# A change to a kernel

A Trainium2 kernel in Tile for eight cores. Each change is traced through the code before it is run; then its result is given, and at the end why.

## The inputs

From the reference program:

~~~python
D_MODEL = 1024
BATCH = 1
SEQ = 1024
DEPTH = 1
CHUNK = 64
Q_BLOCK = 128
HEAD_DIM_RWKV = 64
RWKV_DIM = D_MODEL // 2
RWKV_HEADS = RWKV_DIM // HEAD_DIM_RWKV
DECAY_LORA = 64
ICLR_LORA = 64
GATE_LORA = 160
GN_EPS = 64e-5
MLA_HEADS = D_MODEL // 128
Q_LORA = 384
KV_LORA = 256
QK_NOPE = 64
QK_ROPE = 32
V_HEAD = 64
QK_HEAD = QK_NOPE + QK_ROPE
ROPE_THETA = 10000.0
D_FF = 2752
LN_EPS = 1e-5
RMS_EPS = 1e-6
ALPHA = (2.0 * DEPTH) ** 0.25
BETA = (8.0 * DEPTH) ** -0.25
SHIFT_COLS = 3 * RWKV_DIM + DECAY_LORA + ICLR_LORA + GATE_LORA
MLA_COLS = Q_LORA + KV_LORA + QK_ROPE
IN_COLS = SHIFT_COLS + MLA_COLS + 2 * D_MODEL
kernel_name = "hybrid_rwkv7_mla_macaron_deepnorm"
_first_inputs = setup_float32
~~~

The reference program's inputs, by name, type and shape, before any split over the cores:

~~~text
x: bfloat16 [1, 1024, 1024]
ffn1_w1: bfloat16 [1, 1024, 2752]
ffn1_w3: bfloat16 [1, 1024, 2752]
ffn1_w2: bfloat16 [1, 2752, 1024]
ln1_g: bfloat16 [1, 1024]
ln1_b: bfloat16 [1, 1024]
w_in: bfloat16 [1, 1024, 4544]
mu_shift: bfloat16 [1, 1824]
w0: bfloat16 [1, 512]
w_decay_up: bfloat16 [1, 64, 512]
a0: bfloat16 [1, 512]
w_iclr_up: bfloat16 [1, 64, 512]
w_gate_up: bfloat16 [1, 160, 512]
k_k: bfloat16 [1, 512]
k_a: bfloat16 [1, 512]
r_k: bfloat16 [1, 8, 64]
gn_g: bfloat16 [1, 512]
gn_b: bfloat16 [1, 512]
q_norm_g: bfloat16 [1, 384]
w_q_up: bfloat16 [1, 384, 768]
kv_norm_g: bfloat16 [1, 256]
w_kv_up: bfloat16 [1, 256, 1024]
w_up_rwkv: bfloat16 [1, 512, 1024]
w_up_mla: bfloat16 [1, 512, 1024]
w_o: bfloat16 [1, 1024, 1024]
ln2_g: bfloat16 [1, 1024]
ln2_b: bfloat16 [1, 1024]
ffn2_w1: bfloat16 [1, 1024, 2752]
ffn2_w3: bfloat16 [1, 1024, 2752]
ffn2_w2: bfloat16 [1, 2752, 1024]
ln3_g: bfloat16 [1, 1024]
ln3_b: bfloat16 [1, 1024]
~~~

## The kernel

This version passes the check below. Parts that the changes do not touch are left out, as marked.

~~~python
import numpy as np
import ml_dtypes
import concourse.bass as bass
from concourse import mybir
from concourse.replica_groups import get_hbm_peer
from concourse.libnrt import PhysicalAddress, logical_to_physical_core_id, get_dma_mask_from_physical
BF = mybir.dt.bfloat16
F32 = mybir.dt.float32
AF = mybir.ActivationFunctionType
OP = mybir.AluOpType
AX = mybir.AxisListType
POOL = mybir.EngineType.Pool
G8 = [list(range(8))]
D = 1024
FF = 2752
FH = FF // 2
ALPHA = 2.0 ** 0.25
SHIFT = 1824
MLA0 = 1824
GATE0 = 2496
EM05 = float(np.exp(-0.5))
SCALE = 96.0 ** -0.5
WBUFS = 9
def input_shard_spec():
    return {
        "x": (None, ("core_a", "core_b"), None),
        "ffn1_w1": (None, None, "hbm"),
        "ffn1_w3": (None, None, "hbm"),
        "ffn1_w2": (None, "hbm", None),
    }
# ... lines 31 to 36 left out
    def put(name, a):
        a = np.asarray(a, np.float32)
        cols[name] = (sum(p.shape[1] for p in parts), a.shape[1])
        parts.append(a)
# ... lines 41 to 63 left out
def _core_table():
    inv = 10000.0 ** (-np.arange(0, 32, 2, dtype=np.float32) / 32)
    ang = np.arange(1024, dtype=np.float32)[:, None] * inv[None, :].astype(np.float32)
    t = np.zeros((8, 128, 40), np.float32)
    t[:, :, 0:16] = np.cos(ang).reshape(8, 128, 16)
    t[:, :, 16:32] = np.sin(ang).reshape(8, 128, 16)
    for c in range(1, 8):
        t[c, :, 32 + c - 1] = 1.0
    return t
def kernel(tc, ins, outs):
    nc = tc.nc
    V, S, T, P = nc.vector, nc.scalar, nc.tensor, nc.gpsimd
# ... lines 76 to 83 left out
    I = {k: (ins[k][0] if ins[k].shape[0] == 1 else ins[k]) for k in ins}
# ... lines 85 to 89 left out
    ):
        def slot():
            return wp.tile([128, 4096], BF, name="wchunk", tag="w")
        gate = [None, 0]
        loads = []
        def after(a, b, kind):
            tc.add_manual_dep(a.ins, b.ins.name, mybir.DependencyInfo(kind, mybir.DependencyReason.DATA), reason="order")
        def pin(a, b):
            after(a, b, mybir.DependencyClass.NoSync)
        def dma(out, in_):
            d = nc.sync.dma_start(out=out, in_=in_)
            if gate[0] is not None:
                after(d, gate[0], mybir.DependencyClass.Sync)
                gate[0] = None
            if gate[1]:
                if len(loads) >= gate[1]:
                    after(d, loads[-gate[1]], mybir.DependencyClass.Sync)
                loads.append(d)
        def load(t, o, src, nk, ncol):
            v = t[:, o:o + nk * ncol].rearrange("p (k f) -> p k f", k=nk)
            dma(v, src)
            return v
        def chunk(src, nk, ncol):
            return load(slot(), 0, src, nk, ncol)
        def psum(dt=F32, n=512):
            return pp.tile([128, n], dt, name="psA", tag="a", bufs=3)
        def psm(dt=F32, n=512):
            return pp.tile([128, n], dt, name="psM", tag="m", bufs=2)
        def pst_(dt=F32, n=512):
            return pp.tile([128, n], dt, name="psT", tag="t", bufs=2)
        def psg(dt=F32, n=512):
            return pp.tile([128, n], dt, name="psG", tag="g", bufs=1)
        def flat(t):
            return t[:].rearrange("p j t -> p (j t)")
        xo = sb.tile([128, D], BF, name="xo", tag="q0")
        xp = sb.tile([128, D], BF, name="xp", tag="q1")
        ident_t = sb.tile([128, 128], BF, name="ident_t")
        nc.sync.dma_start(out=xo[:], in_=I["x"][bass.ds(par_ * 128, 128), :])
        S.dma_start(out=ident_t[:], in_=id_d[:, :])
        nc.sync.dma_start(out=xp[:], in_=I["x"][bass.ds(128 - par_ * 128, 128), :])
        ident = ident_t[:]
# ... lines 131 to 140 left out
        cst = sb.tile([128, cst_np.shape[1]], BF, name="cst")
        nc.sync.dma_start(out=cst[:], in_=cst_d[:, :])
        def C(name):
            a, w = ccol[name]
            return cst[:, a:a + w]
        prow = sb.tile([64, 128], BF, name="prow")
        V.memset(prow[:], 0.0)
        mu = I["mu_shift"]
        P.dma_start(out=prow[0:14, :], in_=mu[0:1792].rearrange("(r f) -> r f", f=128))
        P.dma_start(out=prow[14:15, 0:32], in_=mu[1792:1824].rearrange("(r f) -> r f", r=1))
# ... lines 151 to 160 left out
        brow = sb.tile([4, 2, 128], BF, name="brow", tag="r2")
        ind4 = sb.tile([4, 512], BF, name="ind4", tag="W")
        P.dma_start(out=ind4[:], in_=ind_d[:, :])
        P.dma_start(out=brow[:, 0, :], in_=I["w0"].rearrange("(r f) -> r f", r=4))
        P.dma_start(out=brow[:, 1, :], in_=I["a0"].rearrange("(r f) -> r f", r=4))
        ctab = sb.tile([128, 40], F32, name="ctab")
        P.dma_start(out=ctab[:], in_=core_d[bass.ds(pid_p, 1), :, :].rearrange("o p f -> (o p) f"))
# ... lines 168 to 175 left out
        def load_ln(n):
            for s in ("g", "b"):
                t = sb.tile([128, D], BF, name="lnp_" + s)
                dma(t[:], I["%s_%s" % (n, s)].partition_broadcast(128))
                lnp[n + s] = t
# ... lines 181 to 188 left out
        def rsqrt(out, in_, w, eps):
            t = wk.tile([128, 8], F32, name="rs_t")
            V.tensor_scalar(t[:, 0:w], in_, 1.0, eps, OP.mult, OP.add)
            P.tensor_tensor(out, t[:, 0:w], nh1[:].to_broadcast([128, w]), OP.pow)
        epsg = sb.tile([128, 1], F32, name="epsg")
        P.memset(epsg[:], 64e-5)
        c8l2 = sb.tile([128, 1], F32, name="c8l2")
        P.memset(c8l2[:], 8.0 * float(np.log(2.0)))
        nh1 = sb.tile([128, 1], F32, name="nh1")
        P.memset(nh1[:], -0.5)
        def layer_norm(u, n, eps, out, tail=None):
            st = wk.tile([128, 2, 6], F32, name="ln_st")
            for c in range(2):
                V.bn_stats(st[:, c, :], u[:, c * 512:(c + 1) * 512])
            ag = wk.tile([128, 2], F32, name="ln_ag")
            V.bn_aggr(ag[:], st[:].rearrange("p a b -> p (a b)"))
            rs = wk.tile([128, 1], F32, name="ln_rs")
# ... lines 206 to 217 left out
        xT = sb.tile([128, 8, 256], BF, name="xT", tag="t4")
# ... lines 219 to 223 left out
        hT = sb.tile([128, 11, 256], BF, name="ffn1_hT", tag="t7")
        j0 = 0
        for a, b, nco in f1:
            for c0 in range(0, nco, 256):
# ... lines 228 to 236 left out
                si = wk.tile([128, 512], F32, name="ffn_si", tag="si", bufs=3)
# ... lines 238 to 241 left out
        def ffn1_out(t0, last=True):
            po = [psm(), psm()] if last else [psum(), psum()]
            for j in range(11):
                m = 96 if j == 10 else 128
                for h in range(2):
                    T.matmul(po[h][:], lhsT=hT[0:m, j, t0:t0 + 128], rhs=w2c[j // 4][0:m, j % 4, h * 512:(h + 1) * 512],
                             start=(j == 0), stop=(last and j == 10))
            return po
        pq = ffn1_out(128)
        pbf = sb.tile([128, D], BF, name="pbf", tag="q2")
        S.copy(pbf[:, 0:512], pq[0][:])
        V.tensor_copy(pbf[:, 512:1024], pq[1][:])
        prx = sb.tile([128, D], BF, name="prx", tag="q3")
# ... lines 255 to 261 left out
        prm = sb.tile([128, 64], F32, name="prm")
# ... lines 263 to 265 left out
        def pv(name, i):
            r, n = prm_rows[name]
            return prm[:, r + i:r + i + 1]
        omu = sb.tile([128, 15], F32, name="omu")
        V.tensor_scalar(omu[:], prm[:, 0:15], -1.0, 1.0, OP.mult, OP.add)
        der = sb.tile([128, 8], F32, name="der")
# ... lines 272 to 274 left out
        rmask = sb.tile([128, 4, 128], BF, name="rmask", tag="tk")
# ... lines 276 to 279 left out
        u = sb.tile([128, D], F32, name="u")
# ... lines 281 to 286 left out
        wC = load(s1, 0, win[:, :, 1536:1824], 8, 288)
# ... lines 288 to 293 left out
        h1 = sb.tile([128, D], F32, name="h1")
        h1b = sb.tile([128, D], BF, name="h1b")
        h1l = sb.tile([128, D], BF, name="h1l", tag="m0")
        hT1 = sb.tile([128, 8, 129], BF, name="hT1")
        lT1 = sb.tile([128, 8, 128], BF, name="lT1", tag="m1")
        def tail(c, sl):
            S.copy(h1b[:, sl], h1[:, sl])
# ... lines 301 to 314 left out
        halo = sb.tile([128, 8], BF, name="halo")
        V.tensor_copy(halo[:], hT1[:, :, 128])
        halos = sb.tile([128, 8, 8], BF, name="halos")
# ... lines 318 to 321 left out
        hsel = sb.tile([128, 8, 8], F32, name="hsel")
        V.tensor_tensor(hsel[:], halos[:], ctab[:, 32:40].unsqueeze(2).to_broadcast([128, 8, 8]), OP.mult)
        hs1 = sb.tile([128, 8], F32, name="hs1")
# ... lines 325 to 330 left out
        wgu = s3[:, 2048:3072].rearrange("p (k f) -> p k f", k=2)
# ... lines 332 to 339 left out
        load_ln("ln2")
        def proj(w, c0, m, dst):
            for k in range(8):
                T.matmul(dst, lhsT=w[:, k, c0:c0 + m], rhs=hT1[:, k, :], start=(k == 0), stop=(k == 7))
        def shift_a(src, m, mrow):
            t = wk.tile([128, 128], F32, name="sh_t", bufs=2)
            S.activation(t[0:m, :], src[:, 1:129], AF.Identity, scale=omu[0:m, mrow:mrow + 1])
            return t
        def shift(dst, src, m, mrow):
            t = shift_a(src, m, mrow)
            V.scalar_tensor_tensor(dst, src[:, 0:128], prm[0:m, mrow:mrow + 1], t[0:m, :], OP.mult, OP.add)
        def ft(name, dt=F32):
            if name in ("gT", "bg", "RB", "eN"):
                return sb.tile([128, 4, 128], dt, name=name)
            if dt is BF:
                return sb.tile([128, 4, 128], dt, name="b_" + name, tag="b1", bufs=11)
            return sb.tile([128, 4, 128], dt, name="f_" + name, tag="f2", bufs=4)
        def bc(name):
            r, n = prm_rows[name]
            return prm[:, r:r + n].unsqueeze(2).to_broadcast([128, n, 128])
        def proj2(n, jj):
            pr = psm()
            for j in range(2):
                proj(wrkv[n], (2 * jj + j) * 128, 128, pr[:, j * 129:(j + 1) * 129])
            return pr
        def shift2(t, pr, jj, row):
            for j in range(2):
                shift(t[:, 2 * jj + j, :], pr[:, j * 129:(j + 1) * 129], 128, row + 2 * jj + j)
        def merge(main, *sides):
            for _ in main:
                for side, n in sides:
                    for _ in range(n):
                        next(side, 0)
        def drain(g):
            for _ in g:
                pass
        idb = ident.unsqueeze(1).to_broadcast([128, 4, 128])
        elb = None
        E = mybir.EngineType
        msg = sb.tile([128, 8, 192], BF, name="msg")
        lo = sb.tile([128, 3, 128], F32, name="lo")
        lob = sb.tile([128, 3, 128], BF, name="lob")
        sg = sb.tile([128, 2, 128], BF, name="sg")
        eL = sb.tile([128, 4, 129], F32, name="eL")
        Cz = sb.tile([128, 4, 2, 128], BF, name="Cz")
        Rz = sb.tile([128, 4, 2, 128], BF, name="Rz")
# ... lines 386 to 391 left out
        warm = wk.tile([128, 1], F32, name="warm")
        S.activation(warm[:], nh1[:], AF.Exp)
        with tc.manual_schedule(engines={E.PE, E.DVE, E.Activation, E.Pool}):
            pw, pa_ = psum(), psum()
# ... lines 396 to 425 left out
            latf = sb.tile([128, 5, 128], BF, name="lath", tag="g0")
            latl = sb.tile([128, 5, 128], BF, name="latl", tag="g1")
            lsq = sb.tile([128, 5, 128], BF, name="lsq", tag="g2")
            plA, plB = pst_(), pst_()
            pl = [plA[:, j * 128:(j + 1) * 128] for j in range(4)] + [plB[:, 0:128]]
            def lat(s, src, js):
                for j in js:
                    w, c = (wA, j * 128) if j < 4 else (wB, 0)
                    for k in range(8):
                        T.matmul(pl[j], lhsT=w[:, k, c:c + 128], rhs=src[:, k, :], start=False, stop=False, skip_group_check=True)
                if 4 in js:
                    for k in range(8):
                        T.matmul(plB[:, 128:160], lhsT=src[:, k, :], rhs=wB[:, k, 128:160], start=False, stop=False,
                                 skip_group_check=True)
# ... lines 440 to 445 left out
            lat(0, hi, (3, 4))
            rn = ft("rn")
            V.tensor_scalar(flat(rn), pn[:], 1e-24, None, OP.max)
            S.activation(flat(rn), flat(rn), AF.Ln, scale=65536.0)
            S.activation(flat(rn), flat(rn), AF.Exp, scale=-0.5, bias=c8l2[:])
            lat(1, lT1[:], (0, 1, 2, 3))
            T.matmul(plA[:], lhsT=C("zero"), rhs=cst[:, 0:512], start=False, stop=True)
# ... lines 453 to 455 left out
            V.tensor_tensor(flat(fk), flat(fk), flat(kf), OP.add)
            V.tensor_tensor(flat(kh), flat(fk), flat(eN), OP.mult)
            V.tensor_tensor(flat(kk), flat(kk), flat(rn), OP.mult)
            bh, ab = ft("bh", BF), ft("ab")
            for par in range(2):
                ps_ = slice(par * 64, par * 64 + 64)
                V.tensor_tensor(Cz[ps_, :, par, :], kk[ps_], eL[ps_, :, 0:128], OP.mult)
            V.scalar_tensor_tensor(flat(ab), flat(ta), 1.0, flat(kk), OP.add, OP.mult)
            V.scalar_tensor_tensor(flat(bh), flat(ab), 0.5, flat(eN), OP.mult, OP.mult)
            lat(1, lT1[:], (4,))
            T.matmul(plB[:], lhsT=C("zero"), rhs=cst[:, 0:512], start=False, stop=True)
            ng0 = prm_rows["q_norm_g"][0]
            def lat_out(j):
                g = prm[:, ng0 + j:ng0 + j + 1]
                S.activation(latf[:, j, :], pl[j], AF.Identity, scale=g)
                S.activation(lsq[:, j, :], pl[j], AF.Square)
                V.scalar_tensor_tensor(latl[:, j, :], pl[j], g, latf[:, j, :], OP.mult, OP.subtract)
            for j in range(3):
                g = prm[:, ng0 + j:ng0 + j + 1]
                S.activation(latf[:, j, :], pl[j], AF.Identity, scale=g)
                S.activation(lsq[:, j, :], pl[j], AF.Square)
            vf = ft("p_v", BF)
            raw = wk.tile([128, 4, 129], BF, name="sh_0", tag="si", bufs=3)
            t1 = wk.tile([128, 4, 128], F32, name="sh_1", tag="si", bufs=3)
            t2 = wk.tile([128, 4, 128], F32, name="sh_2", tag="si", bufs=3)
            for jj in range(2):
                pr = proj2("v", jj)
                S.copy(raw[:, 2 * jj:2 * jj + 2, :], pr[:, 0:258].rearrange("p (j t) -> p j t", j=2))
            AA = sb.tile([128, 2, 8, 128], BF, name="AA", tag="u")
            ATc, ALc = AA[:, 0], AA[:, 1]
            ATr = sb.tile([128, 8, 128], BF, name="ATr")
            AKc = sb.tile([128, 8, 128], BF, name="AKc", tag="t4")
            AKr = sb.tile([128, 8, 128], BF, name="AKr", tag="m0")
            def heads(p, lh, z, g, swap=False):
                for i in range(4):
                    h = 4 * g + i
                    a, b = lh[:, h // 2, :], z[:, h // 2, h % 2, :]
                    T.matmul(p[:, i * 128:(i + 1) * 128], lhsT=b if swap else a, rhs=a if swap else b, start=True, stop=True)
            def masked(dst, p, mask, g):
                V.tensor_tensor(dst[:, 4 * g:4 * g + 4, :], p[:].rearrange("p (h t) -> p h t", h=4),
                                C(mask).unsqueeze(1).to_broadcast([128, 4, 128]), OP.mult)
            def masked_slow(dst, p, mask, g):
                dv = dst[:, 4 * g:4 * g + 4, :]
                S.copy(dv, p[:].rearrange("p (h t) -> p h t", h=4))
                P.tensor_tensor(dv, dv, C(mask).unsqueeze(1).to_broadcast([128, 4, 128]), OP.mult)
            lv = {}
            def level(l, g, eng):
                t = sb.tile([128, 4, 128], BF, name="lv%d_%d" % (l, g))
                eng.tensor_tensor(t[:], ATc[:, 4 * g:4 * g + 4, :], C("lv%d" % l).unsqueeze(1).to_broadcast([128, 4, 128]), OP.mult)
                lv[l, g] = t
# ... lines 506 to 514 left out
            for g in range(2):
                masked(ATc, pt_[g], "masksu", g)
                level(0, g, V)
                Dt[g] = wk.tile([128, 4, 128], BF, name="Dt%d" % g, bufs=1)
                V.tensor_tensor(Dt[g][:], lv[0, g][:], idb, OP.add)
            masked(ALc, pal, "masksl", 0)
            for g in range(2):
                Dm[g] = wk.tile([128, 4, 128], BF, name="Dm%d" % g, bufs=1)
                p = psum(BF, 1024)
                for i in range(4):
                    T.transpose(p[:, i * 128:(i + 1) * 128], Dt[g][:, i, :], ident)
                S.copy(flat(Dm[g]), p[:, 0:512])
                if g == 0:
                    pal = psum()
                    heads(pal, bh, Cz, 1, True)
            masked(ALc, pal, "masksl", 1)
            P.tensor_tensor(t1[:], raw[:, :, 1:129], omu[:, 8:12].unsqueeze(2).to_broadcast([128, 4, 128]), OP.mult)
            P.tensor_tensor(t2[:], raw[:, :, 0:128], prm[:, 8:12].unsqueeze(2).to_broadcast([128, 4, 128]), OP.mult)
            P.tensor_tensor(flat(vf), flat(t1), flat(t2), OP.add)
            def half(ap, l, odd):
                return ap.rearrange("p (n two b) -> p n two b", two=2, b=1 << l)[:, :, odd, :]
            zt = [wk.tile([128, 2, 256], BF, name="Z%d" % g, bufs=1) for g in range(2)]
            ut = [wk.tile([128, 2, 256], BF, name="Y%d" % g, bufs=1) for g in range(2)]
            def product(g, l, mat, rhs, mask, odd, dst):
                p = psum()
                for i in range(4):
                    T.matmul(p[:, i * 64:(i + 1) * 64], lhsT=mat[:, 4 * g + i, :], rhs=half(rhs[g][:, i, :], l, odd),
                             start=True, stop=True)
                mk = half(C(mask), l, odd).unsqueeze(1).to_broadcast([128, 4, 64 >> l, 1 << l])
                V.tensor_tensor(dst[g][:, l % 2, :].rearrange("p (h n b) -> p h n b", h=4, b=1 << l),
                                p[:, 0:256].rearrange("p (h n b) -> p h n b", h=4, b=1 << l), mk, OP.mult)
            def grow(g, l, mat, d, z, odd):
                p = psum()
                T.matmul(p[:, 0:256], lhsT=ident, rhs=half(flat(d[g]), l, odd), start=True, stop=False)
                for i in range(4):
                    T.matmul(p[:, i * 64:(i + 1) * 64], lhsT=mat[g][:, i, :], rhs=z[g][:, l % 2, i * 64:(i + 1) * 64],
                             start=False, stop=(i == 3))
                S.copy(half(flat(d[g]), l, odd), p[:, 0:256].rearrange("p (n b) -> p n b", b=1 << l))
            def inverse():
                for l in range(1, 6):
# ... lines 555 to 557 left out
                    for g in range(2):
                        product(g, l, ALc, Dt, "lu%d" % l, 1, ut)
                    yield
                    if l < 5:
# ... lines 562 to 567 left out
            X = sb.tile([128, 8, 128], BF, name="X", tag="r2")
            tok = {}
            def token_major(n, src):
                ptt = psm(BF, 1024)
                for j in range(4):
                    T.transpose(ptt[:, j * 128:(j + 1) * 128], src[:, j, :], ident)
                t = sb.tile([128, 512], BF, name="tok_" + n, tag="tk" if n == "k" else "tok_" + n)
                S.copy(t[:], ptt[:, 0:512])
                tok[n] = t
# ... lines 577 to 615 left out
            snd = sb.tile([128, 8, 448], BF, name="snd", tag="t7")
            rcv = sb.tile([128, 8, 448], BF, name="rcv")
            rms = sb.tile([128, 2], F32, name="rms")
            rst = sb.tile([128, 2], F32, name="rst")
            def mla():
# ... lines 621 to 624 left out
                lat_out(3)
                lat_out(4)
                yield
                qpe = sb.tile([128, 9, 32], F32, name="qpe", tag="g3")
                V.tensor_copy(qpe[:, 8, :], plB[:, 128:160])
                pk = pst_()
                for j in range(3):
                    T.matmul(pk[:, 64:65], lhsT=lsq[:, j, :], rhs=C("ones")[:, 0:1], start=(j == 0), stop=(j == 2))
                for j in range(2):
                    T.matmul(pk[:, 65:66], lhsT=lsq[:, 3 + j, :], rhs=C("ones")[:, 0:1], start=(j == 0), stop=(j == 1))
                V.tensor_scalar(rms[:, 0:1], pk[:, 64:65], 1.0 / 384, 1e-6, OP.mult, OP.add)
                V.tensor_scalar(rms[:, 1:2], pk[:, 65:66], 1.0 / 256, 1e-6, OP.mult, OP.add)
                P.tensor_tensor(rst[:], rms[:], nh1[:].to_broadcast([128, 2]), OP.pow)
                yield
                for g in range(2):
# ... lines 640 to 647 left out
                    pqv = pqh[:, 0:384].rearrange("p (h f) -> p h f", h=4)
                    S.activation(snd[:, hs, 0:64], pqv[:, :, 0:64], AF.Identity, scale=rst[:, 0:1])
                    V.scalar_tensor_tensor(snd[:, hs, 96:160], pqv[:, :, 0:64], rst[:, 0:1], snd[:, hs, 0:64], OP.mult, OP.subtract)
                    S.activation(qpe[:, hs, :], pqv[:, :, 64:96], AF.Identity, scale=rst[:, 0:1])
                    yield
                rt = sb.tile([128, 4, 9, 16], F32, name="rt", tag="r3")
# ... lines 654 to 660 left out
                for g in range(2):
# ... lines 662 to 669 left out
                    pkvv = pkv[:].rearrange("p (h f) -> p h f", h=4)
                    S.activation(snd[:, hs, 192:256], pkvv[:, :, 0:64], AF.Identity, scale=rst[:, 1:2])
                    V.scalar_tensor_tensor(snd[:, hs, 288:352], pkvv[:, :, 0:64], rst[:, 1:2], snd[:, hs, 192:256], OP.mult,
                                           OP.subtract)
                    S.activation(snd[:, hs, 384:448], pkvv[:, :, 64:128], AF.Identity, scale=rst[:, 1:2])
                    yield
                rp = sb.tile([128, 9, 32], F32, name="rp", tag="g2")
# ... lines 677 to 691 left out
            def receptance():
                for g in range(2):
                    p = psm()
                    heads(p, bh, Rz, g)
                    masked(ATr, p, "maskiu", g)
                    yield
                for g in range(2):
                    p = psm()
                    heads(p, kh, Rz, g)
                    masked_slow(AKr, p, "maskiu", g)
                    yield
            W = sb.tile([128, 8, 128], BF, name="W", tag="W")
            def solve():
                xs, ys = [None, None], [None, None]
                for g in range(2):
                    px = psm()
                    xs[g] = wk.tile([128, 4, 128], BF, name="Z%d" % g, bufs=1)
                    for i in range(4):
                        T.matmul(px[:, i * 128:(i + 1) * 128], lhsT=Dt[g][:, i, :], rhs=X[:, 4 * g + i, :], start=True, stop=True)
                    (S.copy if g == 0 else V.tensor_copy)(flat(xs[g]), px[:])
                yield
                for g in range(2):
                    py = psm()
                    for i in range(4):
                        T.matmul(py[:, i * 128:(i + 1) * 128], lhsT=lv[6, g][:, i, :], rhs=xs[g][:, i, :], start=True, stop=True)
                    ys[g] = wk.tile([128, 4, 128], BF, name="Y%d" % g, bufs=1)
                    (S.copy if g == 0 else V.tensor_copy)(flat(ys[g]), py[:])
                yield
                for g in range(2):
                    pw2 = psm()
                    T.matmul(pw2[:], lhsT=ident, rhs=flat(xs[g]), start=True, stop=False)
                    for i in range(4):
                        T.matmul(pw2[:, i * 128:(i + 1) * 128], lhsT=Dt[g][:, i, :], rhs=ys[g][:, i, :], start=False, stop=(i == 3))
                    (S.copy if g == 0 else V.tensor_copy)(W[:, 4 * g:4 * g + 4].rearrange("p h f -> p (h f)"), pw2[:])
                yield
            tg = sb.tile([128, 16, 128], BF, name="tg")
            def gate_tiles():
                for q in range(4):
                    p = psg()
                    for j in range(4):
                        for k in range(8):
                            T.matmul(p[:, j * 128:(j + 1) * 128], lhsT=wG[q][:, k, j * 128:(j + 1) * 128], rhs=hi[:, k, :],
                                     start=(k == 0), stop=(k == 7))
                        if j < 3:
                            yield
                    S.activation(tg[:, 4 * q:4 * q + 4, :].rearrange("p j t -> p (j t)"), p[:], AF.Tanh, scale=0.5)
                    yield
            g_gate = gate_tiles()
            drain(g_mla)
            merge(solve(), (g_gate, 1))
            pm = psm()
            for h in range(8):
                j, par = h // 2, h % 2
                o = pm[par * 64:par * 64 + 64, j * 128:(j + 1) * 128]
                hc = slice(h * 64, h * 64 + 64)
                T.matmul(o[:, 0:64], lhsT=W[:, h, 0:64], rhs=tok["b"][:, hc], start=True, stop=False)
                T.matmul(o[:, 0:64], lhsT=ident[:, par * 64:par * 64 + 64], rhs=dP[:, j, par * 64:par * 64 + 64],
                         start=False, stop=True)
                T.matmul(o[:, 64:128], lhsT=tok["b"][:, hc], rhs=W[:, h, 64:128], start=True, stop=False)
                T.matmul(o[:, 64:128], lhsT=tok["k"][:, hc], rhs=tok["v"][:, hc], start=False, stop=True)
            pmv = pm[:].rearrange("p (j c) -> p j c", j=4)
            msgv = msg[:].rearrange("p (j q) c -> p j q c", q=2)
            for par in range(2):
                ps_ = slice(par * 64, par * 64 + 64)
                V.tensor_copy(msgv[ps_, :, par, par * 64:par * 64 + 64], pmv[ps_, :, 0:64])
                S.copy(msgv[ps_, :, par, 128:192], pmv[ps_, :, 64:128])
            mrc = sb.tile([128, 8, 192], BF, name="mrc", tag="r3")
# ... lines 759 to 762 left out
            SS = sb.tile([128, 8, 64], BF, name="SS", tag="g2")
            P.memset(SS[:, 0, :], 0.0)
            qk = {}
            for n, o, tg_ in (("qh", 0, "q0"), ("kh", 192, "q1"), ("ql", 96, "q2"), ("kl", 288, "q3")):
                t = sb.tile([96, 8, 128], BF, name="T_" + n, tag=tg_)
# ... lines 768 to 772 left out
            osd = sb.tile([128, 8, 64], BF, name="osd", tag="g0")
            def attend(i):
                nk = 128 * (i + 1)
                qs = slice(i * 128, i * 128 + 128)
                mx = wk.tile([128, 8], F32, name="mx", bufs=4)
# ... lines 778 to 794 left out
                pr_ = wk.tile([128, 1024], BF, name="prob", tag="si", bufs=3)
# ... lines 796 to 805 left out
                pT = wk.tile([128, 8, 128], BF, name="probT")
# ... lines 807 to 811 left out
                V.tensor_scalar(osd[:, i, :], po_[:, 0:64], mx[:, 5:6], None, OP.mult)
            def attention(blocks):
                live = []
                for i in list(blocks) + [None, None]:
                    if i is not None:
                        live.append(attend(i))
                    for g in reversed(live):
                        if next(g, 0) == 0:
                            live.remove(g)
                        yield
            def scan():
                for c in range(7):
                    pS = psm()
                    T.matmul(pS[:, 0:64], lhsT=ident, rhs=mrc[:, c, 128:192], start=True, stop=False)
                    T.matmul(pS[:, 0:64], lhsT=mrc[:, c, 0:128], rhs=SS[:, c, :], start=False, stop=True)
                    V.tensor_copy(SS[:, c + 1, :], pS[:, 0:64])
                    yield
            RB, bg, gT = ft("RB", BF), ft("bg", BF), ft("gT", BF)
            def output_side():
                pR = psm()
                for h in range(8):
                    j, par = h // 2, h % 2
                    T.matmul(pR[par * 64:par * 64 + 64, j * 128:(j + 1) * 128], lhsT=W[:, h, 0:64], rhs=ATr[:, h, :],
                             start=True, stop=True)
                pRv = pR[:].rearrange("p (j t) -> p j t", j=4)
                for par in range(2):
                    ps_ = slice(par * 64, par * 64 + 64)
                    V.tensor_tensor(RB[ps_], pRv[ps_], Rz[ps_, :, par, :], OP.add)
                yield
            def gate_side():
                pc2 = psg()
                proj(wC, 128, 128, pc2[:, 0:129])
                proj(wC, 256, 32, pc2[0:32, 129:258])
                shift(lo[:, 1, :], pc2[:, 0:129], 128, 13)
                shift(lo[0:32, 2, :], pc2[0:32, 129:258], 32, 14)
                yield
                S.activation(sg[:, 0, :], lo[:, 1, :], AF.Tanh, scale=0.5)
                S.activation(sg[0:32, 1, :], lo[0:32, 2, :], AF.Tanh, scale=0.5)
                P.tensor_scalar(lob[:, 1, :], sg[:, 0, :], 0.5, 0.5, OP.mult, OP.add)
                P.tensor_scalar(lob[0:32, 2, :], sg[0:32, 1, :], 0.5, 0.5, OP.mult, OP.add)
                rk = ft("rk", BF)
                P.tensor_tensor(flat(rk), flat(rf), flat(fk), OP.mult)
                rk2 = ft("rk2", BF)
                P.tensor_tensor(rk2[:], rk[:], bc("r_k"), OP.mult)
                yield
                yield
                pg = psg()
                for j in range(4):
                    js = slice(j * 128, (j + 1) * 128)
                    T.matmul(pg[:, js], lhsT=wgu[:, 0, js], rhs=lob[:, 1, :], start=True, stop=False)
                    T.matmul(pg[:, js], lhsT=wgu[:, 1, js], rhs=lob[:, 2, :], start=False, stop=True)
                S.copy(flat(gT), pg[:])
                yield
                pb_ = psg()
                T.matmul(pb_[:], lhsT=C("bones"), rhs=flat(rk2), start=True, stop=True)
                V.tensor_tensor(flat(bg), pb_[:], flat(vf), OP.mult)
                P.tensor_tensor(bg[:], bg[:], bc("gn_b"), OP.add)
                P.tensor_tensor(flat(bg), flat(bg), flat(gT), OP.mult)
                P.tensor_tensor(gT[:], gT[:], bc("gn_g"), OP.mult)
                yield
            src_ = sb.tile([128, 8, 64], BF, name="Src", tag="g3")
            def tail_streams():
                yield from receptance()
                yield from output_side()
                yield from scan()
                with tc.collective(replica_groups=G8, shared_outs=[src_[:]], sems=1, stream="state") as cc:
                    (recv,) = cc.sems
                    cc.remote_dma_broadcast_einops(src_[:], SS[:], remote_sem=recv, rearrange="R p S f -> S p R f")
                    cc.wait_inc(recv, 16, acquire=[src_[:]])
                yield
                drain(g_gate)
            g_tail = tail_streams()
            merge(attention(range(7, -1, -1)), (g_tail, 1))
            drain(g_tail)
            orc = sb.tile([128, 8, 64], BF, name="orc", tag="g1")
            with tc.collective(replica_groups=G8, shared_outs=[orc[:]], sems=1, stream="att") as cc:
# ... lines 888 to 890 left out
            drain(gate_side())
            warm = wk.tile([128, 1], F32, name="warm")
# ... lines 893 to 895 left out
            def py(h):
                return pY[h % 2 * 64:h % 2 * 64 + 64, h // 2 * 128:(h // 2 + 1) * 128]
# ... lines 898 to 923 left out
            mix = sb.tile([128, 8, 128], BF, name="mix", tag="r2")
# ... lines 925 to 937 left out
            mxb = sb.tile([128, 8, 128], BF, name="mxb", tag="m1")
            for g in range(2):
# ... lines 940 to 946 left out
                t = wk.tile([128, 512], F32, name="mixt", tag="si", bufs=3)
# ... lines 948 to 954 left out
        u2 = sb.tile([128, D], F32, name="u")
# ... lines 956 to 958 left out
        h2 = sb.tile([128, D], F32, name="h1")
        h2b = sb.tile([128, D], BF, name="h1b")
        def tail2(c, sl):
            S.copy(h2b[:, sl], h2[:, sl])
        layer_norm(u2, "ln2", 1e-5 / ALPHA ** 2, h2, tail2)
        hT2 = sb.tile([128, 8, 128], BF, name="hT2", tag="m0")
# ... lines 965 to 988 left out
        hT = sb.tile([128, 22, 128], BF, name="ffn2_hT", tag="t7")
        for c in range(6):
# ... lines 991 to 998 left out
            si = wk.tile([128, 512], F32, name="ffn_si", tag="si", bufs=3)
# ... lines 1000 to 1010 left out
        u3 = sb.tile([128, D], F32, name="u")
# ... lines 1012 to 1014 left out
        ot = sb.tile([128, D], BF, name="h1b")
        layer_norm(u3, "ln3", 1e-5 / ALPHA ** 2, ot)
        ev = [sb.tile([128, D], BF, name="ev%d" % r, tag=t_) for r, t_ in enumerate(("q0", "q1", "q2", "q3", "r2", "W", "m1", "tg"))]
# ... lines 1018 to 1038 left out
~~~

## The check

Each version is built for the chip and then run in the instruction-level simulator with its race detector on. The run must end, and the outputs must be finite and agree with the reference within bounds. A version can fail by a data race, a semaphore race, a deadlock, NaN or inf, wrong values, a read of memory that it has not written, or a refusal by the build. The simulator fills memory that was never written with NaN and refuses most reads of bytes that still belong to an earlier tile. Tile gives a tile its slot at its first write; tiles of one tag take their slots in the order in which the code first writes them, while other ready work may be reordered; a deadlock over slots is found when the kernel is built.

## Change 1, to the kernel above

~~~diff
--- before.py
+++ after.py
@@ -363,8 +363,10 @@
                 proj(wrkv[n], (2 * jj + j) * 128, 128, pr[:, j * 129:(j + 1) * 129])
             return pr
         def shift2(t, pr, jj, row):
+            ts = [shift_a(pr[:, j * 129:(j + 1) * 129], 128, row + 2 * jj + j) for j in range(2)]
             for j in range(2):
-                shift(t[:, 2 * jj + j, :], pr[:, j * 129:(j + 1) * 129], 128, row + 2 * jj + j)
+                V.scalar_tensor_tensor(t[:, 2 * jj + j, :], pr[:, j * 129:j * 129 + 128],
+                                       prm[:, row + 2 * jj + j:row + 2 * jj + j + 1], ts[j][:], OP.mult, OP.add)
         def merge(main, *sides):
             for _ in main:
                 for side, n in sides:
@@ -389,9 +391,9 @@
             P.memset(z[0:64, :, 1], 0.0)
             P.memset(z[64:128, :, 0], 0.0)
         P.memset(msg[:], 0.0)
-        warm = wk.tile([128, 1], F32, name="warm")
-        S.activation(warm[:], nh1[:], AF.Exp)
         with tc.manual_schedule(engines={E.PE, E.DVE, E.Activation, E.Pool}):
+            warm = wk.tile([128, 1], F32, name="warm")
+            S.activation(warm[:], nh1[:], AF.Exp)
             pw, pa_ = psum(), psum()
             for p, b in ((pw, 0), (pa_, 1)):
                 T.matmul(p[:], lhsT=brow[:, b, :], rhs=ind4[:], start=True, stop=False)
@@ -445,7 +447,11 @@
             T.matmul(pn[:], lhsT=C("bones"), rhs=flat(ksq), start=True, stop=True)
             lat(0, hi, (3, 4))
             rn = ft("rn")
+            ke, ab = ft("ke"), ft("ab")
+            V.tensor_tensor(ke[:], kk[:], eL[:, :, 0:128], OP.mult)
             V.tensor_scalar(flat(rn), pn[:], 1e-24, None, OP.max)
+            V.scalar_tensor_tensor(flat(ab), flat(ta), 1.0, flat(eN), OP.add, OP.mult)
+            V.tensor_tensor(flat(kk), flat(kk), flat(ab), OP.mult)
             S.activation(flat(rn), flat(rn), AF.Ln, scale=65536.0)
             S.activation(flat(rn), flat(rn), AF.Exp, scale=-0.5, bias=c8l2[:])
             lat(1, lT1[:], (0, 1, 2, 3))
@@ -455,25 +461,21 @@
             kh = ft("kh", BF)
             V.tensor_tensor(flat(fk), flat(fk), flat(kf), OP.add)
             V.tensor_tensor(flat(kh), flat(fk), flat(eN), OP.mult)
-            V.tensor_tensor(flat(kk), flat(kk), flat(rn), OP.mult)
-            bh, ab = ft("bh", BF), ft("ab")
-            for par in range(2):
+            for par, eng in ((1, P), (0, V)):
                 ps_ = slice(par * 64, par * 64 + 64)
-                V.tensor_tensor(Cz[ps_, :, par, :], kk[ps_], eL[ps_, :, 0:128], OP.mult)
-            V.scalar_tensor_tensor(flat(ab), flat(ta), 1.0, flat(kk), OP.add, OP.mult)
-            V.scalar_tensor_tensor(flat(bh), flat(ab), 0.5, flat(eN), OP.mult, OP.mult)
+                eng.tensor_tensor(Cz[ps_, :, par, :], ke[ps_], rn[ps_], OP.mult)
+            bh = ft("bh", BF)
+            V.scalar_tensor_tensor(flat(bh), flat(kk), 0.5, flat(rn), OP.mult, OP.mult)
             lat(1, lT1[:], (4,))
             T.matmul(plB[:], lhsT=C("zero"), rhs=cst[:, 0:512], start=False, stop=True)
             ng0 = prm_rows["q_norm_g"][0]
-            def lat_out(j):
-                g = prm[:, ng0 + j:ng0 + j + 1]
-                S.activation(latf[:, j, :], pl[j], AF.Identity, scale=g)
+            rms = sb.tile([128, 2], F32, name="rms")
+            rst = sb.tile([128, 2], F32, name="rst")
+            qpe = sb.tile([128, 9, 32], F32, name="qpe", tag="g3")
+            for j in range(5):
+                S.activation(latf[:, j, :], pl[j], AF.Identity, scale=prm[:, ng0 + j:ng0 + j + 1])
                 S.activation(lsq[:, j, :], pl[j], AF.Square)
-                V.scalar_tensor_tensor(latl[:, j, :], pl[j], g, latf[:, j, :], OP.mult, OP.subtract)
-            for j in range(3):
-                g = prm[:, ng0 + j:ng0 + j + 1]
-                S.activation(latf[:, j, :], pl[j], AF.Identity, scale=g)
-                S.activation(lsq[:, j, :], pl[j], AF.Square)
+            S.copy(qpe[:, 8, :], plB[:, 128:160])
             vf = ft("p_v", BF)
             raw = wk.tile([128, 4, 129], BF, name="sh_0", tag="si", bufs=3)
             t1 = wk.tile([128, 4, 128], F32, name="sh_1", tag="si", bufs=3)
@@ -481,6 +483,11 @@
             for jj in range(2):
                 pr = proj2("v", jj)
                 S.copy(raw[:, 2 * jj:2 * jj + 2, :], pr[:, 0:258].rearrange("p (j t) -> p j t", j=2))
+            pk = psg()
+            for j in range(3):
+                T.matmul(pk[:, 64:65], lhsT=lsq[:, j, :], rhs=C("ones")[:, 0:1], start=(j == 0), stop=(j == 2))
+            for j in range(2):
+                T.matmul(pk[:, 65:66], lhsT=lsq[:, 3 + j, :], rhs=C("ones")[:, 0:1], start=(j == 0), stop=(j == 1))
             AA = sb.tile([128, 2, 8, 128], BF, name="AA", tag="u")
             ATc, ALc = AA[:, 0], AA[:, 1]
             ATr = sb.tile([128, 8, 128], BF, name="ATr")
@@ -517,17 +524,16 @@
                 level(0, g, V)
                 Dt[g] = wk.tile([128, 4, 128], BF, name="Dt%d" % g, bufs=1)
                 V.tensor_tensor(Dt[g][:], lv[0, g][:], idb, OP.add)
-            masked(ALc, pal, "masksl", 0)
+            V.tensor_scalar(rms[:, 0:1], pk[:, 64:65], 1.0 / 384, 1e-6, OP.mult, OP.add)
+            V.tensor_scalar(rms[:, 1:2], pk[:, 65:66], 1.0 / 256, 1e-6, OP.mult, OP.add)
+            P.tensor_tensor(rst[:], rms[:], nh1[:].to_broadcast([128, 2]), OP.pow)
+            pals = [pal]
             for g in range(2):
                 Dm[g] = wk.tile([128, 4, 128], BF, name="Dm%d" % g, bufs=1)
                 p = psum(BF, 1024)
                 for i in range(4):
                     T.transpose(p[:, i * 128:(i + 1) * 128], Dt[g][:, i, :], ident)
                 S.copy(flat(Dm[g]), p[:, 0:512])
-                if g == 0:
-                    pal = psum()
-                    heads(pal, bh, Cz, 1, True)
-            masked(ALc, pal, "masksl", 1)
             P.tensor_tensor(t1[:], raw[:, :, 1:129], omu[:, 8:12].unsqueeze(2).to_broadcast([128, 4, 128]), OP.mult)
             P.tensor_tensor(t2[:], raw[:, :, 0:128], prm[:, 8:12].unsqueeze(2).to_broadcast([128, 4, 128]), OP.mult)
             P.tensor_tensor(flat(vf), flat(t1), flat(t2), OP.add)
@@ -555,6 +561,11 @@
                     if l < 5:
                         for g in range(2):
                             product(g, l, ATc, Dm, "lv%d" % l, 0, zt)
+                    if l == 1:
+                        masked(ALc, pals[0], "masksl", 0)
+                        p = psum()
+                        heads(p, bh, Cz, 1, True)
+                        masked(ALc, p, "masksl", 1)
                     for g in range(2):
                         product(g, l, ALc, Dt, "lu%d" % l, 1, ut)
                     yield
@@ -615,26 +626,14 @@
                 yield
             snd = sb.tile([128, 8, 448], BF, name="snd", tag="t7")
             rcv = sb.tile([128, 8, 448], BF, name="rcv")
-            rms = sb.tile([128, 2], F32, name="rms")
-            rst = sb.tile([128, 2], F32, name="rst")
             def mla():
                 for j in range(3):
                     g = prm[:, ng0 + j:ng0 + j + 1]
                     V.scalar_tensor_tensor(latl[:, j, :], pl[j], g, latf[:, j, :], OP.mult, OP.subtract)
                 yield
-                lat_out(3)
-                lat_out(4)
-                yield
-                qpe = sb.tile([128, 9, 32], F32, name="qpe", tag="g3")
-                V.tensor_copy(qpe[:, 8, :], plB[:, 128:160])
-                pk = pst_()
-                for j in range(3):
-                    T.matmul(pk[:, 64:65], lhsT=lsq[:, j, :], rhs=C("ones")[:, 0:1], start=(j == 0), stop=(j == 2))
-                for j in range(2):
-                    T.matmul(pk[:, 65:66], lhsT=lsq[:, 3 + j, :], rhs=C("ones")[:, 0:1], start=(j == 0), stop=(j == 1))
-                V.tensor_scalar(rms[:, 0:1], pk[:, 64:65], 1.0 / 384, 1e-6, OP.mult, OP.add)
-                V.tensor_scalar(rms[:, 1:2], pk[:, 65:66], 1.0 / 256, 1e-6, OP.mult, OP.add)
-                P.tensor_tensor(rst[:], rms[:], nh1[:].to_broadcast([128, 2]), OP.pow)
+                for j in range(3, 5):
+                    g = prm[:, ng0 + j:ng0 + j + 1]
+                    V.scalar_tensor_tensor(latl[:, j, :], pl[j], g, latf[:, j, :], OP.mult, OP.subtract)
                 yield
                 for g in range(2):
                     hs = slice(4 * g, 4 * g + 4)
@@ -647,8 +646,8 @@
                             yield
                     pqv = pqh[:, 0:384].rearrange("p (h f) -> p h f", h=4)
                     S.activation(snd[:, hs, 0:64], pqv[:, :, 0:64], AF.Identity, scale=rst[:, 0:1])
+                    S.activation(qpe[:, hs, :], pqv[:, :, 64:96], AF.Identity, scale=rst[:, 0:1])
                     V.scalar_tensor_tensor(snd[:, hs, 96:160], pqv[:, :, 0:64], rst[:, 0:1], snd[:, hs, 0:64], OP.mult, OP.subtract)
-                    S.activation(qpe[:, hs, :], pqv[:, :, 64:96], AF.Identity, scale=rst[:, 0:1])
                     yield
                 rt = sb.tile([128, 4, 9, 16], F32, name="rt", tag="r3")
                 cosb = ctab[:, 0:16].unsqueeze(1).to_broadcast([128, 9, 16])
@@ -669,9 +668,9 @@
                             yield
                     pkvv = pkv[:].rearrange("p (h f) -> p h f", h=4)
                     S.activation(snd[:, hs, 192:256], pkvv[:, :, 0:64], AF.Identity, scale=rst[:, 1:2])
+                    S.activation(snd[:, hs, 384:448], pkvv[:, :, 64:128], AF.Identity, scale=rst[:, 1:2])
                     V.scalar_tensor_tensor(snd[:, hs, 288:352], pkvv[:, :, 0:64], rst[:, 1:2], snd[:, hs, 192:256], OP.mult,
                                            OP.subtract)
-                    S.activation(snd[:, hs, 384:448], pkvv[:, :, 64:128], AF.Identity, scale=rst[:, 1:2])
                     yield
                 rp = sb.tile([128, 9, 32], F32, name="rp", tag="g2")
                 V.tensor_tensor(rp[:, :, 0:16], rt[:, 0], rt[:, 1], OP.subtract)
@@ -739,22 +738,23 @@
             g_gate = gate_tiles()
             drain(g_mla)
             merge(solve(), (g_gate, 1))
-            pm = psm()
+            pm, pm2 = psm(), psm()
             for h in range(8):
                 j, par = h // 2, h % 2
-                o = pm[par * 64:par * 64 + 64, j * 128:(j + 1) * 128]
+                o = pm[par * 64:par * 64 + 64, j * 64:(j + 1) * 64]
+                o2 = pm2[par * 64:par * 64 + 64, j * 64:(j + 1) * 64]
                 hc = slice(h * 64, h * 64 + 64)
-                T.matmul(o[:, 0:64], lhsT=W[:, h, 0:64], rhs=tok["b"][:, hc], start=True, stop=False)
-                T.matmul(o[:, 0:64], lhsT=ident[:, par * 64:par * 64 + 64], rhs=dP[:, j, par * 64:par * 64 + 64],
+                T.matmul(o, lhsT=W[:, h, 0:64], rhs=tok["b"][:, hc], start=True, stop=False)
+                T.matmul(o, lhsT=ident[:, par * 64:par * 64 + 64], rhs=dP[:, j, par * 64:par * 64 + 64],
                          start=False, stop=True)
-                T.matmul(o[:, 64:128], lhsT=tok["b"][:, hc], rhs=W[:, h, 64:128], start=True, stop=False)
-                T.matmul(o[:, 64:128], lhsT=tok["k"][:, hc], rhs=tok["v"][:, hc], start=False, stop=True)
-            pmv = pm[:].rearrange("p (j c) -> p j c", j=4)
+                T.matmul(o2, lhsT=tok["b"][:, hc], rhs=W[:, h, 64:128], start=True, stop=False)
+                T.matmul(o2, lhsT=tok["k"][:, hc], rhs=tok["v"][:, hc], start=False, stop=True)
+            pmv, pmv2 = (p[:, 0:256].rearrange("p (j c) -> p j c", j=4) for p in (pm, pm2))
             msgv = msg[:].rearrange("p (j q) c -> p j q c", q=2)
             for par in range(2):
                 ps_ = slice(par * 64, par * 64 + 64)
-                V.tensor_copy(msgv[ps_, :, par, par * 64:par * 64 + 64], pmv[ps_, :, 0:64])
-                S.copy(msgv[ps_, :, par, 128:192], pmv[ps_, :, 64:128])
+                V.tensor_copy(msgv[ps_, :, par, par * 64:par * 64 + 64], pmv[ps_])
+                S.copy(msgv[ps_, :, par, 128:192], pmv2[ps_])
             mrc = sb.tile([128, 8, 192], BF, name="mrc", tag="r3")
             with tc.collective(replica_groups=G8, shared_outs=[mrc[:]], sems=1, stream="chunk") as cc:
                 (recv,) = cc.sems
@@ -842,8 +842,9 @@
                 pc2 = psg()
                 proj(wC, 128, 128, pc2[:, 0:129])
                 proj(wC, 256, 32, pc2[0:32, 129:258])
-                shift(lo[:, 1, :], pc2[:, 0:129], 128, 13)
-                shift(lo[0:32, 2, :], pc2[0:32, 129:258], 32, 14)
+                t1_, t2_ = shift_a(pc2[:, 0:129], 128, 13), shift_a(pc2[0:32, 129:258], 32, 14)
+                V.scalar_tensor_tensor(lo[:, 1, :], pc2[:, 0:128], prm[:, 13:14], t1_[:], OP.mult, OP.add)
+                V.scalar_tensor_tensor(lo[0:32, 2, :], pc2[0:32, 129:257], prm[0:32, 14:15], t2_[0:32, :], OP.mult, OP.add)
                 yield
                 S.activation(sg[:, 0, :], lo[:, 1, :], AF.Tanh, scale=0.5)
                 S.activation(sg[0:32, 1, :], lo[0:32, 2, :], AF.Tanh, scale=0.5)
@@ -879,16 +880,18 @@
                     cc.remote_dma_broadcast_einops(src_[:], SS[:], remote_sem=recv, rearrange="R p S f -> S p R f")
                     cc.wait_inc(recv, 16, acquire=[src_[:]])
                 yield
-                drain(g_gate)
-            g_tail = tail_streams()
-            merge(attention(range(7, -1, -1)), (g_tail, 1))
+            def late_gates():
+                yield from gate_side()
+                yield from g_gate
+            g_tail, g_late = tail_streams(), late_gates()
+            merge(attention(range(7, -1, -1)), (g_tail, 1), (g_late, 1))
             drain(g_tail)
             orc = sb.tile([128, 8, 64], BF, name="orc", tag="g1")
             with tc.collective(replica_groups=G8, shared_outs=[orc[:]], sems=1, stream="att") as cc:
                 (recv,) = cc.sems
                 cc.remote_dma_broadcast_einops(orc[:], osd[:], remote_sem=recv, rearrange="R p S f -> S p R f")
                 cc.wait_inc(recv, 16, acquire=[orc[:]])
-            drain(gate_side())
+            drain(g_late)
             warm = wk.tile([128, 1], F32, name="warm")
             S.activation(warm[:], epsg[:], AF.Ln)
             pY = psum()
~~~

### Trace

1. Hunks in order.
   - `shift2`: both `shift_a` tiles (`sh_t`, bufs=2) are made before the two vector ops.
   - `warm` moves inside the manual schedule.
   - `ke` and `ab` (tag `f2`, 4 slots) appear beside `rn`, and `kk` is overwritten.
   - `Cz` and `bh` are rebuilt from `ke`, `kk` and `rn`, with one half of `Cz` on Pool.
   - `rms`, `rst` and `qpe` (tag `g3`) move up, and ScalarE writes all five `latf`/`lsq` columns.
   - `pk` moves from tag `t` to tag `g` (bufs=1).
   - `pal` stays unread until `inverse`, where `ALc` is masked at l=1.
   - `mla` loses the moved work, and two pairs of its instructions swap.
   - `pm` splits into `pm` and `pm2` (tag `m`, 2 slots).
   - `gate_side` calls `shift_a` twice.
   - `late_gates` runs `gate_side`, then `g_gate`, beside attention, and the old `drain(g_gate)` goes.

2. `shift2`. Two `sh_t` tiles fill two slots. `pr[:, j * 129:j * 129 + 128]` equals the old `src[:, 0:128]`, and the next pair waits for the reads of the first. The old loop had the same two tiles per call, so nothing more is live than there are slots. `gate_side` likewise: columns 129:257 are the first 128 of 129:258, `omu[0:32, 14:15]` serves the second tile, and two tiles fit.

3. `warm`. `nh1` was filled by `P.memset` far above, so the read is of written bytes.

4. Values of `Cz` and `bh`. Old: `Cz = kk*rn*eL`. New: `ke = kk*eL` before `kk` is overwritten, then `ke*rn`. Old: `bh = (ta+1)*kk*rn*0.5*eN`. New: `ab = (ta+1)*eN`, `kk = kk*ab`, `bh = kk*0.5*rn`. These are equal up to rounding. Pool takes `Cz[64:128, :, 1, :]` with SBUF operands only, which is legal. The zero halves come from the memsets `z[0:64, :, 1]` and `z[64:128, :, 0]`, which are disjoint.

5. Slots of `f2`. Does `ab` find a fourth slot? `ke`, `rn` and `ab` are live together with `kk`, and possibly with `ta`, `fk` and `kf`. If `kk` and `ta` are both float32 tiles of this tag, then `ab` would be the fifth, and `ta` is read by the very instruction that first writes `ab`. Their dtypes are set in left-out lines (396 to 425), so this stays open.

6. `pk = psg()`. Its five matmuls write columns 64 and 65. The groups follow one another (start at j=0, stop at the end), so the second start clears only bits of a finished group; the Trainium skill's PSUM page says `first_mm` clears bits and leaves data. `lsq` columns 0 to 4 are written before. The two `V.tensor_scalar` reads precede `gate_tiles`, so the single `g` slot is freed before q=0 of the gates.

7. `pal`. It holds one of the three `a` slots while `Dm` and the l=1 products take others. With slots taken from a free pool, each of those is read and released in turn, and two slots serve them. Then `masked(ALc, pals[0], ...)` precedes the `ALc` products, so `ALc` is written before it is read. The order of `pt_` and `pal` lies in left-out lines (506 to 514); the free-pool rule is what keeps this from hanging.

8. `pm`/`pm2`. Each output is 64 columns wide at j*64; for h=0 partitions 0:64 columns 0:64, for h=3 partitions 64:128 columns 64:128, for h=7 columns 192:256. Every group closes before the next starts in the same bank. Both reads cover 0:256, all written. Two `m` slots hold both tiles.

9. `late_gates`. What state is `g_gate` in when it starts? The line `merge(solve(), (g_gate, 1))` advances `g_gate` once per yield of `solve`, and `solve` yields three times (after `xs`, `ys`, `W`).
   - Trip 1: `p = psg()`, j=0, eight matmuls; `if j < 3: yield`.
   - Trip 2: j=1, eight matmuls, yield.
   - Trip 3: j=2, eight matmuls, yield.
   `solve` then ends. The tile `p` of q=0 has been written and owns the only `g` slot. Still to come are the eight matmuls of j=3 and the `S.activation(tg[:, 0:4, ...], p[:], ...)`.

10. Who resumes it? Formerly `drain(g_gate)` at the end of `tail_streams` finished q=0 to q=3, and `drain(gate_side())` came after the attention. Now `merge(attention(...), (g_tail, 1), (g_late, 1))` makes the first `next(g_late)` enter `gate_side`, not `g_gate`. That executes `pc2 = psg()` and `proj(wC, 128, 128, pc2[:, 0:129])`, the first write of a second `g` tile. `g_gate` is resumed only by `yield from g_gate`, after `gate_side` is exhausted.

11. Can `pc2` get a slot? Tag `g` has `bufs=1`, so the write needs the release of `p`, which depends on all accessors of `p`, including j=3 and the Tanh. Those are emitted after all of `gate_side`. Under `tc.manual_schedule` PE, DVE, Activation and Pool keep the written order, so j=3 sits behind the `pc2` matmuls on PE. `pc2` waits for `p`, and `p` waits for instructions behind `pc2`. Could a left-out line have advanced `g_gate` once more between? The printed lines from `merge(solve(), ...)` to the attention show no `next` on it; the left-out ones there lie in the chunk collective, the `qk` loop and `attend`. The old code carried the open tile to its drain in exactly this way, with no other `psg` call printed between. The cycle stands.

12. The remaining edits: the `mla` swaps only reorder reads of the same finished tiles. `qpe[:, 8, :]` is written from `plB[:, 128:160]` after the closing matmul on `plB`. The earlier claim on `g3` cannot be judged against any earlier holder, for want of lines.

13. Weighing. The `g` cycle is certain on the printed lines and is found when the kernel is built, before any value is computed. The possible `f2` shortage would show as the same kind of failure. The forecast is a deadlock over the one `g` slot, held by the half-finished gate tile while `pc2` asks for it.

Verdict before the run: it deadlocks (chance of passing: 4 in 100).

### Result

The version deadlocked.

~~~text
concourse.bass_interp.DeadlockException: Deadlock detected!
Tile ev5_2781 (needed by I-2789, InstMemset from kernel.py::1022) is waiting for a slot of tag 'W' of pool 'sb' (bufs=1); all of that tag's slots are held by W_1467.
Tile wchunk_700 (needed by I-701, InstDMACopy from kernel.py::100) is waiting for a slot of tag 'w' of pool 'wp' (bufs=9); all of that tag's slots are held by wchunk_604, wchunk_680, wchunk_686, wchunk_688, wchunk_690, wchunk_692, wchunk_694, wchunk_696, wchunk_698.
Tile ev0_2776 (needed by I-2784, InstMemset from kernel.py::1022) is waiting for a slot of tag 'q0' of pool 'sb' (bufs=1); all of that tag's slots are held by T_qh_1582.
Tile ev1_2777 (needed by I-2785, InstMemset from kernel.py::1022) is waiting for a slot of tag 'q1' of pool 'sb' (bufs=1); all of that tag's slots are held by T_kh_1593.
Tile ev2_2778 (needed by I-2786, InstMemset from kernel.py::1022) is waiting for a slot of tag 'q2' of pool 'sb' (bufs=1); all of that tag's slots are held by T_ql_1604.
Tile ev3_2779 (needed by I-2787, InstMemset from kernel.py::1022) is waiting for a slot of tag 'q3' of pool 'sb' (bufs=1); all of that tag's slots are held by T_kl_1615.
Tile psG_1653 (needed by I-1654, InstMatmult from kernel.py::343) is waiting for a slot of tag 'g' of pool 'ps' (bufs=1); all of that tag's slots are held by psG_1483.
If the tiles on a line above must be live at the same time, raise bufs= for their tag or give some of them another tag.
Core 0, ins I-703, InstDMACopy from kernel.py::100 deadlocked waiting for instruction I-701, InstDMACopy from kernel.py::100 to complete in instruction I-703
Core 0, ins I-705, InstDMACopy from kernel.py::100 deadlocked waiting for instruction I-703, InstDMACopy from kernel.py::100 to complete in instruction I-705
Core 0, ins I-1655, InstMatmult from kernel.py::343 deadlocked waiting for instruction I-1654, InstMatmult from kernel.py::343 to start in instruction I-1655
[cut]
~~~

## Trying a fix

Steps 9 to 11 found it: psG_1653, wanted by I-1654, is `pc2`; psG_1483, holding tag `g` (bufs=1), is the q=0 gate tile. `g_gate` must close that tile before `gate_side` begins. Swapping the two lines does this and restores the passing version's order.

~~~diff
--- before.py
+++ after.py
@@ -882,6 +882,6 @@
                 yield
             def late_gates():
+                yield from g_gate
                 yield from gate_side()
-                yield from g_gate
             g_tail, g_late = tail_streams(), late_gates()
             merge(attention(range(7, -1, -1)), (g_tail, 1), (g_late, 1))
~~~

The first step of `g_late` emits j=3 and the Tanh of q=0, and each later `g` tile closes before the next. Thirteen gate steps precede `gate_side`, and `g_tail` also takes thirteen, so `rk` and `rk2` come after the last reads of `bh` and `kh`. Still open is whether left-out lines of `attend` share a buffer with `gate_side`, or whether moved work earlier in the change hides a value fault or a race. Chance of passing: 80 in 100.

The patched version passed the check.

The patched version passed, so nothing after the `g` tile fails the check; it was not run on a chip. The swap cures the fault: the first write of `pc2` now waits for the Tanh of q=3, which is written before it. It gives up starting `gate_side` with the attention: thirteen gate steps come first, and how much still overlaps depends on the left-out yields of `attend`. The single run does not prove the other hunks one by one.

## Why change 1 failed

A tile's slot in a tag with `bufs=1` returns only after every access to that tile, and under `tc.manual_schedule` PE keeps the written order. The open gate tile must therefore be carried to its Tanh before `gate_side` first writes that tag on PE. The rule comes from the code and the message. Before the change, `drain(g_gate)` in `tail_streams` finished all gate tiles before `drain(gate_side())`.

On a chip. The build stops while the instructions are being ordered, so no program exists and nothing reaches a chip.

The trace in hindsight. Steps 9 to 11 decided it and hold.

Step 12 is false in "only reorder reads of the same finished tiles": the swapped instructions also write `qpe` and `snd` (columns 96:160, 288:352 and 384:448). The V instructions still follow the writes of the `snd` columns they read, so the swap is harmless.

Step 5 left open whether `ab` finds a fourth `f2` slot; the patched version keeps those tiles and builds, so that suspicion is settled as no fault. Step 7 leaned on the left-out `pt_` and `pal` lines, and step 12's `g3` doubt on unseen holders; the patched version keeps both edits and passes.

To carry over. When the engines keep the written order and a generator is paused while its tile holds the last free slot of a tag, count how many times each `merge` advances it. Check that no other stream's first write of that tag stands ahead of work that the release of the open tile still needs.
